# Attention logits by 64-row matmuls: key layout, head-to-bank assignment and the order of the logit products

A Trainium2 kernel in raw Bass, reviewed for correctness before it was run.

## The reference

~~~python
import math
import jax
import jax.numpy as jnp
from jax import lax
import numpy as np
D_MODEL = 1024
BATCH = 1
SEQ = 256
DEPTH = 2
N_A_LAYERS = DEPTH // 2
N_B_LAYERS = DEPTH - N_A_LAYERS
N_DENSE_LAYERS = (DEPTH + 1) // 2
N_MOE_LAYERS = DEPTH // 2
HGRN_EXPAND = 128
HGRN_HEADS = D_MODEL // HGRN_EXPAND
HGRN_DK = HGRN_EXPAND
HGRN_DV = D_MODEL // HGRN_HEADS
HGRN_CHUNK = 64
SWA_HEAD_DIM = 64
SWA_Q_HEADS = D_MODEL // SWA_HEAD_DIM
SWA_KV_HEADS = 4
SWA_GROUP = SWA_Q_HEADS // SWA_KV_HEADS
WINDOW = 128
REL_BUCKETS = 32
REL_MAX_DIST = 128
D_FF_DENSE = 2816
N_EXPERTS = 8
TOP_K = 2
D_FF_EXPERT = 3584
MOE_BLOCK = 256
NORM_EPS = 1e-6
kernel_name = 'hybrid_hgrn2_swa_yoco_moe'
def rmsnorm(x, gain):
    xf = x.astype(jnp.float32)
    y = xf * lax.rsqrt(jnp.mean(xf * xf, axis=-1, keepdims=True) + NORM_EPS)
    return (y * gain.astype(jnp.float32)).astype(x.dtype)
def hgrn2_mixer(hn, w_in, lb, g_norm, w_out):
    B, S, _ = hn.shape
    nc = S // HGRN_CHUNK
    proj = hn @ w_in
    q, f_raw, i_in, o_gate = jnp.split(proj, 4, axis=-1)
    lbf = lb.astype(jnp.float32)
    f = lbf + (1.0 - lbf) * jax.nn.sigmoid(f_raw.astype(jnp.float32))
    log_f = jnp.log(f)
    k = 1.0 - f
    def to_chunks(t, d):
        return t.astype(jnp.float32).reshape(B, nc, HGRN_CHUNK, HGRN_HEADS, d).transpose(1, 0, 3, 2, 4)
    qc = to_chunks(q, HGRN_DK)
    kc = to_chunks(k, HGRN_DK)
    vc = to_chunks(i_in, HGRN_DV)
    gc = to_chunks(log_f, HGRN_DK)
    causal = jnp.tril(jnp.ones((HGRN_CHUNK, HGRN_CHUNK), dtype=bool))
    def chunk_step(state, inp):
        qt, kt, vt, gt = inp
        b = jnp.cumsum(gt, axis=2)
        rel = b[:, :, :, None, :] - b[:, :, None, :, :]
        decay = jnp.exp(jnp.where(causal[:, :, None], rel, -jnp.inf))
        scores = jnp.einsum('bhtd,bhsd,bhtsd->bhts', qt, kt, decay)
        o = scores @ vt + jnp.einsum('bhtd,bhde->bhte', qt * jnp.exp(b), state)
        b_last = b[:, :, -1:, :]
        new_state = jnp.exp(b_last[:, :, 0, :])[..., None] * state + jnp.einsum(
            'bhsd,bhse->bhde', kt * jnp.exp(b_last - b), vt)
        return new_state, o
    s0 = jnp.zeros((B, HGRN_HEADS, HGRN_DK, HGRN_DV), jnp.float32)
    _, o = lax.scan(chunk_step, s0, (qc, kc, vc, gc))
    o = o.transpose(1, 0, 3, 2, 4).reshape(B, S, HGRN_HEADS, HGRN_DV)
    o = rmsnorm(o, g_norm).reshape(B, S, HGRN_HEADS * HGRN_DV)
    o = o * jax.nn.silu(o_gate.astype(jnp.float32))
    return o.astype(hn.dtype) @ w_out
def shared_kv(h, kv_norm, kv_w, k_gain):
    B, S, _ = h.shape
    nb = S // WINDOW
    hn = rmsnorm(h, kv_norm)
    kv = hn @ kv_w
    k, v = jnp.split(kv, 2, axis=-1)
    k = rmsnorm(k.reshape(B, S, SWA_KV_HEADS, SWA_HEAD_DIM), k_gain)
    v = v.reshape(B, S, SWA_KV_HEADS, SWA_HEAD_DIM)
    def band(t):
        tp = jnp.pad(t.astype(jnp.float32), ((0, 0), (WINDOW, 0), (0, 0), (0, 0)))
        tb = tp.reshape(B, nb + 1, WINDOW, SWA_KV_HEADS, SWA_HEAD_DIM)
        return jnp.concatenate([tb[:, :-1], tb[:, 1:]], axis=2)
    return band(k), band(v)
def rel_bucket(n):
    max_exact = REL_BUCKETS // 2
    nf = jnp.maximum(n, 1).astype(jnp.float32)
    large = max_exact + (jnp.log(nf / max_exact) / math.log(REL_MAX_DIST / max_exact)
                         * (REL_BUCKETS - max_exact)).astype(jnp.int32)
    large = jnp.minimum(large, REL_BUCKETS - 1)
    return jnp.where(n < max_exact, n, large)
def swa_attention(hn, k_band, v_band, w_q, q_gain, sink, rel_bias, w_o):
    B, S, _ = hn.shape
    nb = S // WINDOW
    q = (hn @ w_q).reshape(B, S, SWA_Q_HEADS, SWA_HEAD_DIM)
    q = rmsnorm(q, q_gain)
    qb = q.astype(jnp.float32).reshape(B, nb, WINDOW, SWA_KV_HEADS, SWA_GROUP, SWA_HEAD_DIM)
    scores = jnp.einsum('bnqkgd,bnskd->bnkgqs', qb, k_band) * (SWA_HEAD_DIM ** -0.5)
    qi = jnp.arange(WINDOW)[:, None]
    kj = jnp.arange(2 * WINDOW)[None, :]
    dist = qi + WINDOW - kj
    in_win = (dist >= 0) & (dist < WINDOW)
    bias = rel_bias.astype(jnp.float32)[rel_bucket(jnp.maximum(dist, 0))]
    bias = bias.transpose(2, 0, 1).reshape(SWA_KV_HEADS, SWA_GROUP, WINDOW, 2 * WINDOW)
    first_ok = (jnp.arange(nb)[:, None] > 0) | (jnp.arange(2 * WINDOW)[None, :] >= WINDOW)
    valid = in_win[None, :, :] & first_ok[:, None, :]
    logits = jnp.where(valid[None, :, None, None], scores + bias, -jnp.inf)
    sink_l = sink.astype(jnp.float32).reshape(SWA_KV_HEADS, SWA_GROUP)[None, None, :, :, None, None]
    m = jnp.maximum(jnp.max(logits, axis=-1, keepdims=True), sink_l)
    p = jnp.exp(logits - m)
    probs = p / (jnp.sum(p, axis=-1, keepdims=True) + jnp.exp(sink_l - m))
    out = jnp.einsum('bnkgqs,bnskd->bnqkgd', probs, v_band).reshape(B, S, SWA_Q_HEADS * SWA_HEAD_DIM)
    return out.astype(hn.dtype) @ w_o
def swiglu(hn, w_gate, w_up, w_down):
    return (jax.nn.silu(hn @ w_gate) * (hn @ w_up)) @ w_down
def moe_swiglu(hn, w_router, w_gate, w_up, w_down):
    B, S, D = hn.shape
    T = B * S
    A = T * TOP_K
    xt = hn.reshape(T, D)
    logits = (xt @ w_router).astype(jnp.float32)
    top_logit, top_idx = lax.top_k(logits, TOP_K)
    gates = jax.nn.softmax(top_logit, axis=-1)
    flat_e = top_idx.reshape(A)
    flat_tok = jnp.repeat(jnp.arange(T, dtype=jnp.int32), TOP_K)
    flat_g = gates.reshape(A)
    order = jnp.argsort(flat_e, stable=True)
    s_e = flat_e[order]
    s_tok = flat_tok[order]
    s_g = flat_g[order]
    counts = jnp.bincount(flat_e, length=N_EXPERTS)
    padded = (counts + MOE_BLOCK - 1) // MOE_BLOCK * MOE_BLOCK
    pad_end = jnp.cumsum(padded)
    pad_start = pad_end - padded
    grp_start = jnp.cumsum(counts) - counts
    dest = pad_start[s_e] + jnp.arange(A) - grp_start[s_e]
    m_pad = A + N_EXPERTS * MOE_BLOCK
    n_blk = m_pad // MOE_BLOCK
    row_tok = jnp.zeros((m_pad,), jnp.int32).at[dest].set(s_tok)
    row_g = jnp.zeros((m_pad,), jnp.float32).at[dest].set(s_g)
    blk_e = jnp.minimum(jnp.searchsorted(pad_end, jnp.arange(n_blk) * MOE_BLOCK, side='right'),
                        N_EXPERTS - 1)
    xs = xt[row_tok].reshape(n_blk, MOE_BLOCK, D)
    def expert_block(args):
        xb, e = args
        hid = jax.nn.silu(xb @ w_gate[e]) * (xb @ w_up[e])
        return hid @ w_down[e]
    yb = lax.map(expert_block, (xs, blk_e)).reshape(m_pad, D)
    y = jnp.zeros((T, D), hn.dtype).at[row_tok].add(
        (yb.astype(jnp.float32) * row_g[:, None]).astype(hn.dtype))
    return y.reshape(B, S, D)
def setup_inputs(seed: int = 0) -> dict:
    key = jax.random.key(seed)
    ks = jax.random.split(key, 24)
    D = D_MODEL
    f32 = jnp.float32
    def w(k, shape, fan_in):
        return jax.random.normal(k, shape, f32) * (fan_in ** -0.5)
    def gain(k, shape):
        return 1.0 + 0.05 * jax.random.normal(k, shape, f32)
    q_width = SWA_Q_HEADS * SWA_HEAD_DIM
    kv_width = 2 * SWA_KV_HEADS * SWA_HEAD_DIM
    return {
        'x': jax.random.normal(ks[0], (BATCH, SEQ, D), f32),
        'hgrn_w_in': w(ks[1], (N_A_LAYERS, D, 4 * D), D),
        'hgrn_lb': 0.1 * jax.random.normal(ks[2], (DEPTH + 1, D), f32),
        'hgrn_gnorm': gain(ks[3], (N_A_LAYERS, HGRN_DV)),
        'hgrn_w_out': w(ks[4], (N_A_LAYERS, D, D), D),
        'swa_w_q': w(ks[5], (N_B_LAYERS, D, q_width), D),
        'swa_q_gain': gain(ks[6], (N_B_LAYERS, SWA_HEAD_DIM)),
        'swa_sink': jax.random.normal(ks[7], (N_B_LAYERS, SWA_Q_HEADS), f32),
        'swa_w_o': w(ks[8], (N_B_LAYERS, q_width, D), q_width),
        'kv_norm': gain(ks[9], (D,)),
        'kv_w': w(ks[10], (D, kv_width), D),
        'k_gain': gain(ks[11], (SWA_HEAD_DIM,)),
        'rel_bias': 0.5 * jax.random.normal(ks[12], (REL_BUCKETS, SWA_Q_HEADS), f32),
        'attn_norm': gain(ks[13], (DEPTH, D)),
        'ffn_norm': gain(ks[14], (DEPTH, D)),
        'ffn_w_gate': w(ks[15], (N_DENSE_LAYERS, D, D_FF_DENSE), D),
        'ffn_w_up': w(ks[16], (N_DENSE_LAYERS, D, D_FF_DENSE), D),
        'ffn_w_down': w(ks[17], (N_DENSE_LAYERS, D_FF_DENSE, D), D_FF_DENSE),
        'moe_router': w(ks[18], (N_MOE_LAYERS, D, N_EXPERTS), D),
        'moe_w_gate': w(ks[19], (N_MOE_LAYERS, N_EXPERTS, D, D_FF_EXPERT), D),
        'moe_w_up': w(ks[20], (N_MOE_LAYERS, N_EXPERTS, D, D_FF_EXPERT), D),
        'moe_w_down': w(ks[21], (N_MOE_LAYERS, N_EXPERTS, D_FF_EXPERT, D), D_FF_EXPERT),
    }
def reference(x, hgrn_w_in, hgrn_lb, hgrn_gnorm, hgrn_w_out, swa_w_q, swa_q_gain, swa_sink,
              swa_w_o, kv_norm, kv_w, k_gain, rel_bias, attn_norm, ffn_norm, ffn_w_gate,
              ffn_w_up, ffn_w_down, moe_router, moe_w_gate, moe_w_up, moe_w_down):
    h = x
    lb_all = jnp.cumsum(jax.nn.softmax(hgrn_lb.astype(jnp.float32), axis=0), axis=0)
    k_band = None
    v_band = None
    for l in range(DEPTH):
        hn = rmsnorm(h, attn_norm[l])
        if l < N_A_LAYERS:
            a = l
            h = h + hgrn2_mixer(hn, hgrn_w_in[a], lb_all[l], hgrn_gnorm[a], hgrn_w_out[a])
        else:
            bi = l - N_A_LAYERS
            h = h + swa_attention(hn, k_band, v_band, swa_w_q[bi], swa_q_gain[bi], swa_sink[bi],
                                  rel_bias, swa_w_o[bi])
        hn = rmsnorm(h, ffn_norm[l])
        if l % 2 == 0:
            h = h + swiglu(hn, ffn_w_gate[l // 2], ffn_w_up[l // 2], ffn_w_down[l // 2])
        else:
            h = h + moe_swiglu(hn, moe_router[l // 2], moe_w_gate[l // 2], moe_w_up[l // 2],
                               moe_w_down[l // 2])
        if l == N_A_LAYERS - 1:
            k_band, v_band = shared_kv(h, kv_norm, kv_w, k_gain)
    return h
_drawn_inputs = setup_inputs
def setup_inputs(seed=0):
    import zlib
    import numpy as np
    out = dict(_drawn_inputs(seed))
    spreads = {}
    factors = {}
    for name, (base, spread) in spreads.items():
        noise = np.random.default_rng([zlib.crc32(name.encode()), seed]).standard_normal(out[name].shape)
        drawn = base * np.exp(spread * noise) if base else spread * noise
        out[name] = jnp.asarray(drawn.astype(out[name].dtype))
    for name, factor in factors.items():
        out[name] = (out[name] * factor).astype(out[name].dtype)
    return out
~~~

## The kernel before

This version passed the check below.

Parts that the change does not touch are left out, as marked.

~~~python
import math
from contextlib import ExitStack
import numpy as np
import concourse.bass as bass
from concourse import mybir
P = 128
D = 1024
KT = D // P
T = 256
TT = T // P
HEADS, HD = 8, 128
CH = 64
NCH = T // CH
QH, KVH, AD = 16, 4, 64
GRP = QH // KVH
WIN = 128
BUCKETS, MAX_DIST = 32, 128
FF = 2816
E, FE = 8, 3584
FKT = FE // P
EPS = 1e-6
MASKED = -1e30
CW = 2048
RAW, SPLIT = 6, 3
LEAD = 2
N_IN, N_OUT, N_FF, N_DOWN, N_K, N_Q, N_V, N_O = 16, 4, 2 * FF // 256, FF // 256, 1, 4, 1, 4
C_OUT = N_IN
C_FF = C_OUT + N_OUT
C_DOWN = C_FF + N_FF
C_KV = C_DOWN + N_DOWN
C_Q = C_KV + N_K
C_V = C_Q + N_Q
C_O = C_V + N_V
C_MOE = C_O + N_O
CAP, GRPS, GTOK = 96, 3, 32
SUPERS = ((0, 512), (2048, 384))
N_UP, N_DN = 4 * KT, FE // 256
UP_RING, DN_RING = RAW + 2, 7
MAX_ITEMS = 13
ROWS = 1408
ZERO_ROW = ROWS - 1
K_ID, K_ANTI, K_TRI, K_STRICT, K_IOTA, K_HOT, K_MASK, K_END = 0, 128, 256, 640, 768, 896, 1280, 1664
K_ZERO, K_ALL = K_END, K_END + D
# ... lines 44 to 66 left out
def build_program(nc, a, out):
    f32, f32r = mybir.dt.float32, mybir.dt.float32r
    i32, u32 = mybir.dt.int32, mybir.dt.uint32
    ALU, ACT, AX = mybir.AluOpType, mybir.ActivationFunctionType, mybir.AxisListType
    MUL, ADD, SUB = ALU.mult, ALU.add, ALU.subtract
# ... lines 72 to 97 left out
    scratch = nc.dram_tensor("bias_rows", [QH, 3 * P], f32, kind="Internal").ap()
    slot_rows = nc.dram_tensor("slot_rows", [ROWS, D], f32, kind="Internal").ap()
    x_rows = slot_rows.rearrange("r (q d) -> (r q) d", q=4)
    ctx = ExitStack()
    with ctx:
        def sb(stack, name, shape, dt=f32):
            return stack.enter_context(nc.sbuf_tensor(name, shape, dt))
        def sem(name):
            return ctx.enter_context(nc.semaphore(name))
# ... lines 107 to 149 left out
        og = sb(s, "og", [P, TT, D])
        sc = sb(s, "sc", [P, 2, 3 * P])
        mid = sb(s, "mid", [P, HEADS, NCH])
        tot = sb(s, "tot", [P, HEADS, NCH])
        dec = sb(s, "dec", [P, 6, HEADS])
        s.close()
        s = ExitStack()
        mid_hi = sb(s, "mid_hi", [P, FF // P, T], f32r)
        mid_lo = sb(s, "mid_lo", [P, FF // P, T], f32r)
        ff_silu = sb(s, "ff_silu", [P, 2, 512])
        ff_hid = sb(s, "ff_hid", [P, 2, 512])
        s.close()
        s = ExitStack()
        bias_rev = sb(s, "bias_rev", [P, QH, 2 * P])
        vt = sb(s, "vt", [P, TT, 256])
        kT = sb(s, "kT", [P, 2, KVH, T])
        aqT = sb(s, "aqT", [P, QH // 2, T])
        prs = [sb(s, "pr0", [P, 12, P])]
        pTs = [sb(s, "pT0", [P, 12, P])]
        kvs = ExitStack()
        kv_hi = sb(kvs, "kv_hi", [P, KT, T], f32r)
        kv_lo = sb(kvs, "kv_lo", [P, KT, T], f32r)
        kvs.close()
        pairs = ExitStack()
        prs.append(sb(pairs, "pr1", [P, 12, P]))
        pTs.append(sb(pairs, "pT1", [P, 12, P]))
        pairs.close()
        over_kv = sb(s, "over_kv", [P, 2 * KT * T])
        kk = pTs[0][:, 0:4, :].rearrange("p (t k) c -> p t (k c)", t=TT)
        ksq = prs[0][:, 0:4, :].rearrange("p (t k) c -> p t (k c)", t=TT)
        k2 = prs[0][:, 4:12, :].rearrange("p (t g) (i e) -> p t g i e", t=TT, i=2)
        mx = sb(s, "mx", [P, KVH, TT, GRP])
        negm = sb(s, "negm", [P, KVH, TT, GRP])
        sinkd = sb(s, "sinkd", [P, KVH, TT, GRP])
        rsum = sb(s, "rsum", [P, KVH, TT, GRP])
        s.close()
        dense.close()
# ... lines 187 to 227 left out
        banks = [ctx.enter_context(nc.psum_tensor(f"bank{i}", [P, 512], f32)) for i in range(8)]
# ... lines 229 to 271 left out
        lb_exp = sem("lb_exp")
        ln_ready = sem("ln_ready")
        rel_ready = sem("rel_ready")
        exp_ready = sem("exp_ready")
        q_scaled = sem("q_scaled")
        expk_ready = sem("expk_ready")
        dec_ready = sem("dec_ready")
        decays = sem("decays")
        hgrn_ready = sem("hgrn_ready")
        keep_ready = sem("keep_ready")
        og_ready = sem("og_ready")
        y_ready = sem("y_ready")
        o_done = sem("o_done")
        sq_ready = sem("sq_ready")
        ssq_ready = sem("ssq_ready")
        keys_zeroed = sem("keys_zeroed")
        silu_ready = sem("silu_ready")
        hid_ready = sem("hid_ready")
        mid_rounded = sem("mid_rounded")
        mid_split = sem("mid_split")
        kv_out = sem("kv_out")
        logits_full = sem("logits_full")
        negm_ready = sem("negm_ready")
        exps_ready = sem("exps_ready")
        probs_ready = sem("probs_ready")
        hn_ready = sem("hn_ready")
        logit_full = sem("logit_full")
        lgT_ready = sem("lgT_ready")
        mask_ready = sem("mask_ready")
        rank_full = sem("rank_full")
        gap_ready = sem("gap_ready")
        gap_exp = sem("gap_exp")
        routed = sem("routed")
        first_sel = sem("first_sel")
        up_full = [sem(f"up_full{i}") for i in range(UP_RING)]
        dn_full = [sem(f"dn_full{i}") for i in range(DN_RING)]
        up_used = sem("up_used")
        dn_used = sem("dn_used")
# ... lines 310 to 339 left out
        LOGIT_BANKS = ([banks[2], banks[3], banks[0]], [banks[4], banks[5], banks[1]])
        OUT_BANKS = [[banks[2], banks[3]], [banks[0], banks[4]]]
        TURN_ATT = 2 + HEADS + 4 + TT + 4 + 4 * KVH
        GROUPS = ((0, 0), (0, 1), (1, 0), (1, 1))
        FRESH_1 = [banks[4], banks[5], banks[2], banks[3]]
        FRESH_2 = {(0, 0): banks[6], (0, 1): banks[7], (1, 0): banks[4], (1, 1): banks[5]}
        LO_FFN, LO_KV, LO_Q = 4, 8, 12
        END_BANKS = [banks[1], banks[2], banks[5], banks[0]]
        TURN0 = TURN_ATT + 4
        @block.sync
        def _(sp):
# ... lines 351 to 361 left out
            for c, src in enumerate(stream):
# ... lines 363 to 365 left out
                if c == C_FF + 4:
                    rows = a["moe_router"][0].rearrange("(q m c i) e -> q m i c e", m=4, c=4, i=GTOK)
                    for m in range(4):
                        part = router[GTOK * m:GTOK * m + GTOK, :, :].rearrange("p (c q) e -> p q c e", c=4)
                        for q in range(2):
                            sp.dma_start(part[:, q], rows[q, m]).then_inc(router_loaded, 16)
                if c >= RAW:
                    sp.wait_ge(split_ready, c - RAW + 1)
# ... lines 374 to 426 left out
            sp.wait_ge(stored, 16 * TT * 2)
        @block.gpsimd
        def _(pool):
            own = [0]
# ... lines 431 to 434 left out
            def inverse_root(i):
                pool.wait_ge(stats_ready, TT * i)
                mine = tok_rstd[:, i - 1, :]
                then(nc.gpsimd.tensor_scalar(mine, tok_sum[:, i - 1, :], 1.0 / D, EPS, MUL, ADD))
                nc.gpsimd.tensor_tensor(mine, mine, minus_half[:, :], ALU.pow).then_inc(rstd_ready, 1)
            then(nc.gpsimd.memset(minus_half[:, :], -0.5))
            inverse_root(1)
            keep = xs[:, :, :].rearrange("p t d -> p (t d)")
            then(nc.gpsimd.memset(keep, 1.0))
            nc.gpsimd.memset(keep.rearrange("p (c s) -> p c s", s=CH)[:, :, 0:1], 0.0).then_inc(keep_ready, 1)
            pool.wait_ge(proj_free, N_IN - 8)
            for t in range(TT):
                g = og[:, t, :].rearrange("p (h e) -> p h e", e=HD)
                nc.gpsimd.tensor_tensor(g, g, gnorm[:, :].unsqueeze(1).to_broadcast([P, HEADS, HD]), MUL).then_inc(og_ready, 1)
            inverse_root(2)
            inverse_root(3)
            nc.gpsimd.memset(kT[:, :, :, :].rearrange("p i g t -> p (i g t)"), 0.0).then_inc(keys_zeroed, 1)
            inverse_root(4)
            pool.wait_ge(chunk_used, C_MOE)
            nc.gpsimd.memset(yb[:, :], 0.0).then_inc(yb_ready, 1)
            pool.wait_ge(slots_ready, 1)
            pool.wait_ge(rows_zeroed, 16)
            for t in range(TT):
                for i in range(2):
                    for c in range(4):
                        pool.wait_ge(up_used, 8 * t + 4 * i + c + 1)
                        pool.sem_inc(pool_pace, 1)
                        to = bass.IndirectOffsetOnAxis(ap=slot[:, t, i, c:c + 1], axis=0)
                        nc.gpsimd.indirect_dma_start(out=x_rows, out_offset=to, in_=xs[:, t, 256 * c:256 * c + 256],
                                                     in_offset=None).then_inc(spread[t][i], 16)
            pool.wait_ge(routed, 1)
            n_before = pool.value_load(items[0:1, 17:18], min_val=E - 1, max_val=MAX_ITEMS - 1)
# ... lines 467 to 469 left out
            for t in range(TT):
                for i in range(2):
                    at = bass.IndirectOffsetOnAxis(ap=early_slot[:, t, i:i + 1], axis=0)
                    nc.gpsimd.indirect_dma_start(out=early[:, t, i, :], out_offset=None, in_=slot_rows, in_offset=at).then_inc(fetched[t][i], 16)
            for i in range(2):
                for t in range(TT):
                    pool.wait_ge(fetched[t][i], 16)
                    rows = early[:, t, i, :]
                    then(nc.gpsimd.tensor_scalar(rows, rows, gate[:, t, i:i + 1], None, MUL))
                    if i:
                        pool.wait_ge(early_added, t + 1)
                    nc.gpsimd.tensor_tensor(h[:, t, :], h[:, t, :], rows, ADD).then_inc(early_added, 1)
        @block.scalar
        def _(act):
# ... lines 484 to 495 left out
            def round_to(c_last):
                while nxt[0] <= c_last:
                    c = nxt[0]
                    round_chunk(c, c % RAW, 16 * (c // RAW + 1), c % SPLIT)
                    nxt[0] += 1
            def head_roots(at, n, width, count):
                act.wait_ge(ssq_ready, count)
                nc.scalar.activation(rstd[:, at:at + n], ssq[:, at:at + n], ACT.Sqrt, bias=eps[:, :], scale=1.0 / width).then_inc(root_ready, 1)
            def norm_stats(i, tiles=range(TT)):
                for t in tiles:
# ... lines 506 to 516 left out
            def turn_split(hi):
                for u in range(4):
                    act.wait_ge(turned, ta[0] + 1)
                    bank = turn[ta[0] % 2]
                    nc.scalar.activation(hi[:, 2 * u:2 * u + 2, :], bank[:, :].rearrange("p (k t) -> p k t", k=2),
# ... lines 522 to 542 left out
            half_chunk = lambda buf, part: buf[:, 0, 1024 * part:1024 * part + 1024]
            act.wait_ge(turn_free, 1)
            round_x((0, 1))
            act.wait_ge(first_full, 16)
# ... lines 547 to 553 left out
            act.wait_ge(lb_logit, 1)
            nc.scalar.activation(lb[:, 0:3, :], lb[:, 0:3, :], ACT.Exp).then_inc(lb_exp, 1)
            round_to(LEAD - 1)
            ta[0] += 2
            flatT = lambda buf: buf[:, :, :].rearrange("p h t -> p (h t)")
            for c in range(N_IN):
# ... lines 560 to 572 left out
                if part == 0:
                    act.wait_ge(feat_free, c + 1)
                    rows = fT[:, 2 * i:2 * i + 2, :].rearrange("p h t -> p (h t)")
                    nc.scalar.activation(rows, rows, ACT.Sigmoid).then_inc(f_sigmoid, 1)
                elif part >= 2:
                    dst = val if part == 2 else og
# ... lines 579 to 585 left out
                if c == 8:
                    act.wait_ge(rel_ready, 1)
                    nc.scalar.activation(flatT(eT), flatT(gT), ACT.Exp).then_inc(exp_ready, 1)
                if c == 10:
                    act.wait_ge(q_scaled, 1)
                    nc.scalar.activation(flatT(eT), flatT(gT), ACT.Exp, scale=-1.0).then_inc(expk_ready, 1)
                    act.wait_ge(decays, 1)
                    nc.scalar.activation(dec[:, :, :], dec[:, :, :], ACT.Exp).then_inc(dec_ready, 1)
            nc.scalar.activation(warm[:, :], eps[:, :], ACT.Sqrt)
            for i in range(2):
# ... lines 596 to 629 left out
            rows = bass.AP(tensor=scratch.tensor, offset=first.offset, ap=[[1, P], [3 * P, QH], [1, 2 * P]])
            act.dma_start(bias_rev[:, :, :], rows).then_inc(bias_loaded, 16)
            round_to(C_Q + 1)
            act.wait_ge(chunk_used, C_KV + 1)
# ... lines 634 to 642 left out
            def query_roots(half):
                for t in range(TT):
# ... lines 645 to 648 left out
                    nc.scalar.activation(xs[:, t, 512 * half:512 * half + 512], banks[2 + 2 * half + t][:, :],
                                         ACT.Square, scale=tok_rstd[:, 2, t:t + 1]).then_inc(sq_ready, 1)
                head_roots(QH * half, QH, AD, 4 + 1 + TT * (half + 1))
            round_to(C_Q + 3)
            query_roots(0)
# ... lines 654 to 657 left out
            def att_round(g):
                use = ta[0] + 4 * g + 3
                act.wait_ge(turned, use + 1)
                nc.scalar.activation(ht_hi[:, 2 * g:2 * g + 2, :],
                                     turn[use % 2][:, :].rearrange("p (k t) -> p k t", k=2), ACT.Copy).then_inc(turn_hi, 1)
            for g in range(KVH):
                if g >= 2:
                    att_round(g - 2)
                act.wait_ge(negm_ready, g + 1)
                pr = prs[g % 2]
                l = LOGIT_BANKS[g % 2]
                for hh in range(GRP):
                    nc.scalar.activation(pr[:, hh, :], l[0][:, P * hh:P * hh + P], ACT.Exp, bias=negm[:, g, 0, hh:hh + 1],
                                         accum_out=rsum[:, g, 0, hh:hh + 1])
                for hh in range(GRP):
                    ins = nc.scalar.activation(pr[:, 4 + 2 * hh:6 + 2 * hh, :].rearrange("p k c -> p (k c)"),
                                               l[1 + hh // 2][:, 256 * (hh % 2):256 * (hh % 2) + 256], ACT.Exp,
                                               bias=negm[:, g, 1, hh:hh + 1], accum_out=rsum[:, g, 1, hh:hh + 1])
                nc.scalar.activation(sinkd[:, g, :, :], sinkd[:, g, :, :], ACT.Exp).then_inc(exps_ready, 1)
                if g == 0:
                    act.wait_ge(chunk_used, C_V + 1)
                    for t in range(TT):
                        nc.scalar.activation(vt[:, t, :], banks[1][:, 256 * t:256 * t + 256], ACT.Copy,
                                             scale=tok_rstd[:, 2, t:t + 1]).then_inc(kv_out, 1)
            att_round(KVH - 2)
            round_to(C_O + 3)
            att_round(KVH - 1)
            ta[0] += 4 * KVH
            assert ta[0] == TURN_ATT
            round_to(C_MOE - 1)
            norm_stats(3)
            ta[0] += 4
            act.wait_ge(gap_ready, 1)
            nc.scalar.activation(gate[:, :, 1:2], gate[:, :, 1:2], ACT.Exp).then_inc(gap_exp, 1)
            nc.scalar.activation(warm[:, :], eps[:, :], ACT.Silu)
            assert ta[0] == TURN0 and nxt[0] == C_MOE
            act.wait_ge(routed, 1)
            n_items = act.value_load(items[0:1, 16:17], min_val=E, max_val=MAX_ITEMS)
            with act.Fori(0, n_items) as n:
                for sup, (_, w) in enumerate(SUPERS):
                    act.wait_ge(up_used, n * N_UP + (2 * sup + 1) * KT)
                    if sup:
# ... lines 700 to 712 left out
        def _(dve):
# ... lines 714 to 740 left out
            def turn_rest(hi, lo):
                for u in range(4):
                    dve.wait_ge(turn_hi, rounded[0] + 1)
                    bank = turn[td[0] % 2]
                    nc.vector.tensor_tensor(lo[:, 2 * u:2 * u + 2, :], bank[:, :].rearrange("p (k t) -> p k t", k=2),
                                            plain(hi[:, 2 * u:2 * u + 2, :]), SUB).then_inc(turn_free, 1)
                    td[0] += 1
                    rounded[0] += 1
            def turn_copy(dst, part=None):
                dve.wait_ge(turned, td[0] + 1)
                src = turn[td[0] % 2][:, :] if part is None else turn[td[0] % 2][:, 0:part]
                if len(dst.shape) == 3:
                    src = src.rearrange("p (a b) -> p a b", a=dst.shape[1])
                nc.vector.tensor_copy(dst, src).then_inc(turn_free, 1)
                td[0] += 1
            def add_part(c, done, group, bank, scale):
# ... lines 757 to 768 left out
            turn_copy(cols[:, :], 64)
            dve.wait_ge(turn_free, 1)
            def rest_x(pairs):
                for u in pairs:
# ... lines 773 to 801 left out
            def mask_scores(hd):
                dve.wait_ge(turned, td[0] + 1)
                if hd >= 2:
                    dve.wait_ge(o_done, hd - 1)
                nc.vector.tensor_tensor(sc[:, hd % 2, :], turn[td[0] % 2][:, 0:3 * P], const[:, K_TRI:K_TRI + 3 * P],
                                        MUL).then_inc(turn_free, 1)
                td[0] += 1
            flatT = lambda buf: buf[:, :, :].rearrange("p h t -> p (h t)")
# ... lines 810 to 815 left out
            for c in range(N_IN):
# ... lines 817 to 822 left out
                if c == 2:
                    dve.wait_ge(turned, td[0] + 1)
                    nc.vector.tensor_tensor(bias_row[:, :], turn[td[0] % 2][0:QH, 0:3 * P], const[0:QH, K_MASK:K_MASK + 3 * P],
                                            ADD).then_inc(bias_made, 1)
                    dve.wait_ge(bias_made, 1)
                    then(nc.vector.tensor_scalar(qgain[:, :], qgain[:, :], AD ** -0.5, None, MUL))
                    nc.vector.tensor_tensor(kgain[:, :], kgain[:, :], qgain[:, :], MUL).then_inc(turn_free, 1)
                    td[0] += 1
                if c < 4:
# ... lines 832 to 877 left out
            def head_sums(n):
                b = 2 * (n % 2) + n // 2
                dve.wait_ge(sq_ready, n + 1)
                nc.vector.tensor_reduce(ssq[:, 4 * n:4 * n + 4],
                                        eT[:, 2 * b:2 * b + 2, :].rearrange("p h t -> p (h t)").rearrange("p (n e) -> p n e", e=HD),
                                        AX.X, ADD).then_inc(ssq_ready, 1)
            for hd in range(4, HEADS):
                mask_scores(hd)
# ... lines 886 to 962 left out
            kflat = kk[:, :, :].rearrange("p t c -> p (t c)")
            nc.vector.tensor_reduce(ssq[:, 0:TT * KVH], heads(ksq[:, :, :].rearrange("p t c -> p (t c)")), AX.X, ADD).then_inc(ssq_ready, 1)
            dve.wait_ge(root_ready, 3)
            then(nc.vector.reciprocal(rstd[:, 0:TT * KVH], rstd[:, 0:TT * KVH]))
            then(nc.vector.tensor_tensor(heads(kflat), heads(kflat), rstd[:, 0:TT * KVH].unsqueeze(2).to_broadcast([P, TT * KVH, AD]), MUL))
            for i in range(2):
                nc.vector.tensor_tensor(k2[:, :, :, i, :].rearrange("p t g e -> p (t g) e"), heads(kflat),
                                        kgain[:, :].unsqueeze(1).to_broadcast([P, TT * KVH, AD]), MUL).then_inc(keys_ready, 1)
            rest_to(C_Q + 3)
            def query_sums(half):
                for t in range(TT):
                    dve.wait_ge(sq_ready, 4 + TT * half + t + 1)
                    at = QH * half + 8 * t
                    nc.vector.tensor_reduce(ssq[:, at:at + 8], heads(xs[:, t, 512 * half:512 * half + 512]), AX.X, ADD).then_inc(ssq_ready, 1)
            def query_norms(half):
                dve.wait_ge(root_ready, 4 + half)
                both = rstd[:, QH * half:QH * half + QH]
                then(nc.vector.reciprocal(both, both))
                for t in range(TT):
                    at = QH * half + 8 * t
                    part = rstd[:, at:at + 8]
                    then(nc.vector.tensor_scalar(part, part, tok_rstd[:, 2, t:t + 1], None, MUL))
                    nc.vector.tensor_tensor(heads(xs[:, t, 512 * half:512 * half + 512]), heads(banks[2 + 2 * half + t][:, :]),
                                            part.unsqueeze(2).to_broadcast([P, 8, AD]), MUL).then_inc(q_normed, 1)
            query_sums(0)
            query_norms(0)
            dve.wait_ge(keys_zeroed, 1)
            for t in range(TT):
                dve.wait_ge(turned, td[0] + 1)
                for i in range(2):
                    rows = slice(AD * i, AD * i + AD)
                    ins = nc.vector.tensor_copy(kT[rows, i, :, P * t:P * t + P],
                                                turn[td[0] % 2][rows, :].rearrange("p (g c) -> p g c", g=KVH))
                ins.then_inc(turn_free, 1)
                td[0] += 1
            for t in range(TT):
                turn_copy(aqT[:, 0:4, P * t:P * t + P])
            rest_to(C_O)
            query_sums(1)
            query_norms(1)
            def largest(g):
                l = LOGIT_BANKS[g % 2]
                dve.wait_ge(logits_full, 3 * g + 1)
                then(nc.vector.reduce_max(mx[:, g, 0, :], l[0][:, :].rearrange("p (h k) -> p h k", h=4), axis=AX.X))
                for i in range(2):
                    dve.wait_ge(logits_full, 3 * g + 2 + i)
                    then(nc.vector.reduce_max(mx[:, g, 1, 2 * i:2 * i + 2], l[1 + i][:, :].rearrange("p (h k) -> p h k", h=2), axis=AX.X))
                snk = sink[:, GRP * g:GRP * g + GRP].unsqueeze(1).to_broadcast([P, TT, GRP])
                then(nc.vector.tensor_tensor(mx[:, g, :, :], mx[:, g, :, :], snk, ALU.max))
                nc.vector.tensor_tensor(sinkd[:, g, :, :], snk, mx[:, g, :, :], SUB)
                nc.vector.tensor_scalar(negm[:, g, :, :], mx[:, g, :, :], -1.0, None, MUL).then_inc(negm_ready, 1)
            def normalise(g):
                pr = prs[g % 2]
                dve.wait_ge(exps_ready, g + 1)
                then(nc.vector.tensor_tensor(rsum[:, g, :, :], rsum[:, g, :, :], sinkd[:, g, :, :], ADD))
                then(nc.vector.reciprocal(rsum[:, g, :, :], rsum[:, g, :, :]))
                nc.vector.tensor_tensor(pr[:, 0:4, :], pr[:, 0:4, :], rsum[:, g, 0, :].unsqueeze(2).to_broadcast([P, 4, P]),
                                        MUL).then_inc(probs_ready, 1)
                p1 = pr[:, 4:12, :].rearrange("p (h k) c -> p h (k c)", k=2)
                nc.vector.tensor_tensor(p1, p1, rsum[:, g, 1, :].unsqueeze(2).to_broadcast([P, 4, 2 * P]), MUL).then_inc(probs_ready, 1)
            def att_rest(g):
                dve.wait_ge(turn_hi, rounded[0] + 1)
                nc.vector.tensor_tensor(ht_lo[:, 2 * g:2 * g + 2, :], turn[td[0] % 2][:, :].rearrange("p (k t) -> p k t", k=2),
                                        plain(ht_hi[:, 2 * g:2 * g + 2, :]), SUB).then_inc(turn_free, 1)
                rounded[0] += 1
                td[0] += 1
            largest(0)
            for t in range(TT):
                turn_copy(aqT[:, 4:8, P * t:P * t + P])
            rest_to(C_O + 1)
            normalise(0)
# ... lines 1034 to 1169 left out
        def _(pe):
            tp = [0]
            ident = const[:, K_ID:K_ID + P]
            def product(dst, st, mv, first, last):
                nc.tensor.matmul(dst, st[0], mv[0], start=first, stop=False)
                nc.tensor.matmul(dst, st[0], mv[1], start=False, stop=False)
                return nc.tensor.matmul(dst, st[1], mv[0], start=False, stop=last)
            def turn_bank():
                if tp[0] >= 2:
                    pe.wait_ge(turn_free, tp[0] - 1)
                bank = turn[tp[0] % 2]
                tp[0] += 1
                return bank
            def turn_rows(rows, quarters=range(4)):
                for u in quarters:
                    bank = turn_bank()
                    for k in range(2):
                        for t in range(TT):
                            kt = 2 * u + k
                            ins = nc.tensor.transpose(bank[:, 256 * k + P * t:256 * k + P * t + P],
                                                      rows(t)[:, P * kt:P * kt + P], ident)
                    ins.then_inc(turned, 1)
            def turn_fresh(t, half, at):
                pe.wait_ge(h_part, at + 2 * t + half + 1)
                bank = FRESH_2[(t, half)]
                for k in range(4):
# ... lines 1196 to 1204 left out
            def split_since(since, kt):
                if since is not None and kt % 2 == 0:
                    pe.wait_ge(turn_free, since + kt // 2 + 1)
            def to_features(c, bank, hi, lo, fresh=None):
                if c > 0:
# ... lines 1210 to 1223 left out
                ins.then_inc(chunk_used, 1)
            def to_rows(c, width, kts, k0, n_k, hi, lo, dst, since=None, tell=False, fresh=None, then_turn=None):
                pe.wait_ge(split_ready, c + 1)
                wh, wl = split_view(w_hi, c, width), split_view(w_lo, c, width)
# ... lines 1228 to 1252 left out
            pe.wait_ge(vecs_loaded, 16 * 4)
            nc.tensor.transpose(turn_bank()[:, 0:64], vecs[:, :], const[0:64, K_ID:K_ID + 64]).then_inc(turned, 1)
            for t in range(TT):
                pe.wait_ge(x_loaded[t], 16)
# ... lines 1257 to 1273 left out
            for c in range(14):
# ... lines 1275 to 1277 left out
                if c == 1:
                    pe.wait_ge(consts_loaded, 16)
                    pe.wait_ge(params_loaded, 16 * 7)
                    nc.tensor.matmul(turn_bank()[0:QH, 0:3 * P], rel[:, :], const[0:BUCKETS, K_HOT:K_HOT + 3 * P],
                                     start=True, stop=True).then_inc(turned, 1)
            pe.wait_ge(hgrn_ready, 1)
            def scores(hd):
# ... lines 1285 to 1295 left out
                whole(0, P + CH, CH, key(2), later(2, 3, 1))
                whole(CH, P, P, key(3), qT[:, hd, P:T]).then_inc(turned, 1)
            def readout(hd):
                pe.wait_ge(turn_free, score_use[hd])
                at = HD * (hd % 4)
                d0 = banks[hd // 4][:, at:at + HD]
# ... lines 1302 to 1305 left out
                nc.tensor.matmul(d1, s_[:, 2 * P:3 * P], v0, start=True, stop=False)
                nc.tensor.matmul(d1, s_[:, P:2 * P], v1, start=False, stop=True).then_inc(o_done, 1)
            score_use = []
            scores(0)
# ... lines 1310 to 1324 left out
            for i in range(N_OUT):
                to_rows(C_OUT + i, D, 2, 2 * i, KT, ht_hi, ht_lo, lambda t, q: banks[2 * t + q][:, :], since, "parts",
                        then_turn=0 if i == N_OUT - 1 else None)
            for b in range(FF // 256):
                if b >= 2:
                    pe.wait_ge(hid_ready, b - 1)
                for i in range(2):
                    to_features(C_FF + 2 * b + i, banks[2 * (b % 2) + i], ht_hi, ht_lo,
                                {0: LO_FFN + 3, 4: LO_FFN + 4} if b + i == 0 else None)
                    if b + i == 0:
                        spread_row(1)
            down_bank = [[banks[4], banks[5]], [banks[2], banks[3]]]
            for i in range(N_DOWN):
                pe.wait_ge(mid_split, i + 1)
                to_rows(C_DOWN + i, D, 2, 2 * i, FF // P, mid_hi, mid_lo, lambda t, q: down_bank[t][q][:, :], None, "parts",
                        then_turn=4 if i == N_DOWN - 1 else None)
            logit_banks = ((0, 0, GRP), (1, 0, 2), (1, 2, GRP))
            def biases(g, b):
                t, first, last = logit_banks[b]
                nc.tensor.matmul(LOGIT_BANKS[g % 2][b][:, :], const[:, K_ANTI:K_ANTI + P],
                                 bias_rev[:, GRP * g + first:GRP * g + last, 2 * P - P * (t + 1):2 * P],
                                 start=True, stop=False)
            two_tiles = lambda bank: lambda t, q: bank[:, 256 * t:256 * t + 256]
            def queries(i):
                half, part = divmod(i, 2)
                to_rows(C_Q + i, 512, 4, 4 * part, KT, ht_hi, ht_lo, lambda t, q: banks[2 + 2 * half + t][:, :], None, "tile",
                        fresh={(t, 0): LO_Q + 2 * t + part + 1 for t in range(TT)} if half == 0 else None)
            queries_turned = []
            def turn_queries(half):
                for t in range(TT):
                    pe.wait_ge(q_normed, TT * half + t + 1)
                    bank = turn_bank()
                    for k in range(4):
                        ins = nc.tensor.transpose(bank[:, P * k:P * k + P], xs[:, t, P * (4 * half + k):P * (4 * half + k) + P], ident)
                    ins.then_inc(turned, 1)
                queries_turned.append(tp[0])
            to_rows(C_KV, 256, KT, 0, KT, kv_hi, kv_lo, two_tiles(banks[0]),
                    fresh={(t, 4 * half): LO_KV + 2 * t + half + 1 for t, half in GROUPS})
            for i in range(N_Q - 1):
                queries(i)
            pe.wait_ge(keys_ready, 2)
            for t in range(TT):
                bank = turn_bank()
                for g in range(KVH):
                    ins = nc.tensor.transpose(bank[:, P * g:P * g + P], k2[:, t, g, :, :].rearrange("p i e -> p (i e)"), ident)
                ins.then_inc(turned, 1)
            turn_queries(0)
            queries(N_Q - 1)
            def logits(g):
                if g >= 2:
                    pe.wait_ge(exps_ready, g - 1)
                for b, (t, first, last) in enumerate(logit_banks):
                    seen = P * (t + 1)
                    if b == 2 and g < 2:
                        pe.wait_ge(kv_out, (2 + g) * TT)
                    biases(g, b)
                    if g % 2 == 0:
                        pe.wait_ge(turn_free, queries_turned[g // 2] - (TT - 1 - t))
                    for hh in range(first, last):
                        head = GRP * g + hh
                        ins = nc.tensor.matmul(LOGIT_BANKS[g % 2][b][:, seen * (hh - first):seen * (hh - first) + seen],
                                               aqT[:, head // 2, P * t:P * t + P], kT[:, hh % 2, g, 0:seen],
                                               start=False, stop=hh == last - 1)
                    ins.then_inc(logits_full, 1)
            def turn_probs(g):
                for u in range(3):
                    bank = turn_bank()
                    pe.wait_ge(probs_ready, 2 * g + (1 if u == 0 else 2))
                    for k in range(4):
                        ins = nc.tensor.transpose(bank[:, P * k:P * k + P], prs[g % 2][:, 4 * u + k, :], ident)
                    ins.then_inc(turned, 1)
                return tp[0]
            def attend(g, turned_by):
                pT = pTs[g % 2]
                pe.wait_ge(turn_free, turned_by)
                bank = turn_bank()
                for hh in range(GRP):
                    row, at = AD * (hh % 2), 256 * (hh // 2)
                    v = [vt[:, t, AD * g:AD * g + AD] for t in range(TT)]
                    d = bank[row:row + AD, at:at + 2 * P]
                    nc.tensor.matmul(d[:, 0:P], v[0], pT[:, hh, :], start=True, stop=True)
                    nc.tensor.matmul(d[:, P:2 * P], v[0], pT[:, 4 + 2 * hh, :], start=True, stop=False)
                    ins = nc.tensor.matmul(d[:, P:2 * P], v[1], pT[:, 5 + 2 * hh, :], start=False, stop=True)
                ins.then_inc(turned, 1)
            pe.wait_ge(bias_loaded, 16)
            logits(0)
# ... lines 1411 to 1414 left out
            def project_out(i):
                pe.wait_ge(turn_free, attended[i])
                to_rows(C_O + i, D, 2, 2 * i, KT, ht_hi, ht_lo, lambda t, q: OUT_BANKS[t][q][:, :], None, "parts")
            for g in range(KVH):
# ... lines 1419 to 1425 left out
                if g == KVH - 2:
                    pe.wait_ge(exps_ready, KVH)
                    project_out(0)
            assert tp[0] == TURN_ATT
# ... lines 1430 to 1432 left out
            for u in range(4 + 1):
# ... lines 1434 to 1436 left out
                if u >= 1:
                    pe.wait_ge(turn_free, since + u)
                    if u == 1:
                        pe.wait_ge(router_loaded, 16 * 8)
# ... lines 1441 to 1455 left out
            nc.tensor.matmul(r[2], every, m[0], start=True, stop=False)
            nc.tensor.matmul(r[2], every, m[1], start=False, stop=True).then_inc(rank_full, 1)
            def gather(j):
                for t in range(TT):
# ... lines 1460 to 1515 left out
            for t in range(TT):
                for half in range(2):
                    nc.tensor.matmul(END_BANKS[2 * t + half][:, :], end_selT[:, P * t:P * t + P], yb[:, 512 * half:512 * half + 512],
                                     start=True, stop=True).then_inc(end_full, 1)
_INS = ["x", "hgrn_w_in", "hgrn_lb", "hgrn_gnorm", "hgrn_w_out", "swa_w_q", "swa_q_gain", "swa_sink", "swa_w_o",
        "kv_norm", "kv_w", "k_gain", "rel_bias", "attn_norm", "ffn_norm", "ffn_w_gate", "ffn_w_up", "ffn_w_down",
        "moe_router", "moe_w_gate", "moe_w_up", "moe_w_down"]
def kernel(**inputs):
# ... lines 1524 to 1528 left out
    aps = {name: nc.dram_tensor(f"in_{name}", v.shape, mybir.dt.from_np(v.dtype), kind="ExternalInput").ap()
           for name, v in arrays.items()}
    out = nc.dram_tensor("out", (1, T, D), mybir.dt.float32, kind="ExternalOutput").ap()
# ... lines 1532 to 1535 left out
~~~

## The change

Each attention head contracts over only 64 dimensions. The keys are therefore stored once per group, with a copy in each half of the partitions, instead of in two zero-padded tensors. An even head multiplies on rows 0-63 of the tensor engine and an odd head on rows 64-127, so neighbouring products can overlap. For the second query tile the even heads go to one PSUM bank and the odd heads to another. The products are ordered so that the two row halves work in different banks, with `even_rows` holding back the odd heads that share the first tile's bank.

~~~diff
--- before.py
+++ after.py
@@ -161,9 +161,9 @@
         s.close()
         s = ExitStack()
         bias_rev = sb(s, "bias_rev", [P, QH, 2 * P])
         vt = sb(s, "vt", [P, TT, 256])
-        kT = sb(s, "kT", [P, 2, KVH, T])
+        kT = sb(s, "kT", [P, KVH, T])
         aqT = sb(s, "aqT", [P, QH // 2, T])
         prs = [sb(s, "pr0", [P, 12, P])]
         pTs = [sb(s, "pT0", [P, 12, P])]
         kvs = ExitStack()
@@ -283,15 +283,15 @@
         y_ready = sem("y_ready")
         o_done = sem("o_done")
         sq_ready = sem("sq_ready")
         ssq_ready = sem("ssq_ready")
-        keys_zeroed = sem("keys_zeroed")
         silu_ready = sem("silu_ready")
         hid_ready = sem("hid_ready")
         mid_rounded = sem("mid_rounded")
         mid_split = sem("mid_split")
         kv_out = sem("kv_out")
         logits_full = sem("logits_full")
+        even_rows = sem("even_rows")
         negm_ready = sem("negm_ready")
         exps_ready = sem("exps_ready")
         probs_ready = sem("probs_ready")
         hn_ready = sem("hn_ready")
@@ -447,9 +447,8 @@
                 g = og[:, t, :].rearrange("p (h e) -> p h e", e=HD)
                 nc.gpsimd.tensor_tensor(g, g, gnorm[:, :].unsqueeze(1).to_broadcast([P, HEADS, HD]), MUL).then_inc(og_ready, 1)
             inverse_root(2)
             inverse_root(3)
-            nc.gpsimd.memset(kT[:, :, :, :].rearrange("p i g t -> p (i g t)"), 0.0).then_inc(keys_zeroed, 1)
             inverse_root(4)
             pool.wait_ge(chunk_used, C_MOE)
             nc.gpsimd.memset(yb[:, :], 0.0).then_inc(yb_ready, 1)
             pool.wait_ge(slots_ready, 1)
@@ -670,9 +669,9 @@
                     nc.scalar.activation(pr[:, hh, :], l[0][:, P * hh:P * hh + P], ACT.Exp, bias=negm[:, g, 0, hh:hh + 1],
                                          accum_out=rsum[:, g, 0, hh:hh + 1])
                 for hh in range(GRP):
                     ins = nc.scalar.activation(pr[:, 4 + 2 * hh:6 + 2 * hh, :].rearrange("p k c -> p (k c)"),
-                                               l[1 + hh // 2][:, 256 * (hh % 2):256 * (hh % 2) + 256], ACT.Exp,
+                                               l[1 + hh % 2][:, 256 * (hh // 2):256 * (hh // 2) + 256], ACT.Exp,
                                                bias=negm[:, g, 1, hh:hh + 1], accum_out=rsum[:, g, 1, hh:hh + 1])
                 nc.scalar.activation(sinkd[:, g, :, :], sinkd[:, g, :, :], ACT.Exp).then_inc(exps_ready, 1)
                 if g == 0:
                     act.wait_ge(chunk_used, C_V + 1)
@@ -985,29 +984,22 @@
                     nc.vector.tensor_tensor(heads(xs[:, t, 512 * half:512 * half + 512]), heads(banks[2 + 2 * half + t][:, :]),
                                             part.unsqueeze(2).to_broadcast([P, 8, AD]), MUL).then_inc(q_normed, 1)
             query_sums(0)
             query_norms(0)
-            dve.wait_ge(keys_zeroed, 1)
-            for t in range(TT):
-                dve.wait_ge(turned, td[0] + 1)
-                for i in range(2):
-                    rows = slice(AD * i, AD * i + AD)
-                    ins = nc.vector.tensor_copy(kT[rows, i, :, P * t:P * t + P],
-                                                turn[td[0] % 2][rows, :].rearrange("p (g c) -> p g c", g=KVH))
-                ins.then_inc(turn_free, 1)
-                td[0] += 1
+            for t in range(TT):
+                turn_copy(kT[:, :, P * t:P * t + P])
             for t in range(TT):
                 turn_copy(aqT[:, 0:4, P * t:P * t + P])
             rest_to(C_O)
             query_sums(1)
             query_norms(1)
             def largest(g):
                 l = LOGIT_BANKS[g % 2]
-                dve.wait_ge(logits_full, 3 * g + 1)
+                for i in (1, 0):
+                    dve.wait_ge(logits_full, 3 * g + 2 - i)
+                    then(nc.vector.reduce_max(mx[:, g, 1, i:GRP:2], l[1 + i][:, :].rearrange("p (h k) -> p h k", h=2), axis=AX.X))
+                dve.wait_ge(logits_full, 3 * g + 3)
                 then(nc.vector.reduce_max(mx[:, g, 0, :], l[0][:, :].rearrange("p (h k) -> p h k", h=4), axis=AX.X))
-                for i in range(2):
-                    dve.wait_ge(logits_full, 3 * g + 2 + i)
-                    then(nc.vector.reduce_max(mx[:, g, 1, 2 * i:2 * i + 2], l[1 + i][:, :].rearrange("p (h k) -> p h k", h=2), axis=AX.X))
                 snk = sink[:, GRP * g:GRP * g + GRP].unsqueeze(1).to_broadcast([P, TT, GRP])
                 then(nc.vector.tensor_tensor(mx[:, g, :, :], mx[:, g, :, :], snk, ALU.max))
                 nc.vector.tensor_tensor(sinkd[:, g, :, :], snk, mx[:, g, :, :], SUB)
                 nc.vector.tensor_scalar(negm[:, g, :, :], mx[:, g, :, :], -1.0, None, MUL).then_inc(negm_ready, 1)
@@ -1337,13 +1329,13 @@
             for i in range(N_DOWN):
                 pe.wait_ge(mid_split, i + 1)
                 to_rows(C_DOWN + i, D, 2, 2 * i, FF // P, mid_hi, mid_lo, lambda t, q: down_bank[t][q][:, :], None, "parts",
                         then_turn=4 if i == N_DOWN - 1 else None)
-            logit_banks = ((0, 0, GRP), (1, 0, 2), (1, 2, GRP))
+            logit_banks = ((0, slice(0, GRP)), (1, slice(0, GRP, 2)), (1, slice(1, GRP, 2)))
             def biases(g, b):
-                t, first, last = logit_banks[b]
+                t, heads = logit_banks[b]
                 nc.tensor.matmul(LOGIT_BANKS[g % 2][b][:, :], const[:, K_ANTI:K_ANTI + P],
-                                 bias_rev[:, GRP * g + first:GRP * g + last, 2 * P - P * (t + 1):2 * P],
+                                 bias_rev[:, GRP * g:GRP * g + GRP, :][:, heads, 2 * P - P * (t + 1):2 * P],
                                  start=True, stop=False)
             two_tiles = lambda bank: lambda t, q: bank[:, 256 * t:256 * t + 256]
             def queries(i):
                 half, part = divmod(i, 2)
@@ -1372,21 +1364,31 @@
             queries(N_Q - 1)
             def logits(g):
                 if g >= 2:
                     pe.wait_ge(exps_ready, g - 1)
-                for b, (t, first, last) in enumerate(logit_banks):
-                    seen = P * (t + 1)
+                for b in range(3):
                     if b == 2 and g < 2:
                         pe.wait_ge(kv_out, (2 + g) * TT)
                     biases(g, b)
-                    if g % 2 == 0:
-                        pe.wait_ge(turn_free, queries_turned[g // 2] - (TT - 1 - t))
-                    for hh in range(first, last):
-                        head = GRP * g + hh
-                        ins = nc.tensor.matmul(LOGIT_BANKS[g % 2][b][:, seen * (hh - first):seen * (hh - first) + seen],
-                                               aqT[:, head // 2, P * t:P * t + P], kT[:, hh % 2, g, 0:seen],
-                                               start=False, stop=hh == last - 1)
-                    ins.then_inc(logits_full, 1)
+                if g % 2 == 0:
+                    pe.wait_ge(turn_free, queries_turned[g // 2])
+                def one_head(t, hh, told, by):
+                    head, seen = GRP * g + hh, P * (t + 1)
+                    rows = slice(AD * (hh % 2), AD * (hh % 2) + AD)
+                    bank, at = (0, P * hh) if t == 0 else (1 + hh % 2, 2 * P * (hh // 2))
+                    ins = nc.tensor.matmul(LOGIT_BANKS[g % 2][bank][:, at:at + seen], aqT[rows, head // 2, P * t:P * t + P],
+                                           kT[rows, g, 0:seen], start=False, stop=told)
+                    if by is not None:
+                        ins.then_inc(by, 1)
+                one_head(0, 0, False, None)
+                one_head(1, 1, False, None)
+                one_head(0, 2, False, even_rows)
+                one_head(1, 3, True, logits_full)
+                one_head(1, 0, False, None)
+                pe.wait_ge(even_rows, g + 1)
+                one_head(0, 1, False, None)
+                one_head(1, 2, True, logits_full)
+                one_head(0, 3, True, logits_full)
             def turn_probs(g):
                 for u in range(3):
                     bank = turn_bank()
                     pe.wait_ge(probs_ready, 2 * g + (1 if u == 0 else 2))
~~~

## The check

The check is the build for the chip, then a run in the instruction-level simulator with its race detector on. The run must end, and the outputs must be finite and agree with the reference within bounds. The ways it can end:

A. it passes
B. a data race: two accesses to the same memory (SBUF, PSUM or DRAM) that nothing orders, a PSUM bank conflict among them
C. a semaphore race: a wait that different increments can meet, or an increment or clear that is not ordered with a wait and can change what the wait sees
D. deadlock or hang: instructions wait on each other for ever, whether the build finds the cycle, the simulator stops, or the run times out
E. NaN or inf turns up in an output or on the way
F. wrong values: finite, but they differ from the reference by more than the check allows
G. a read of memory that was never written or still holds another tile's data, or an access out of bounds
H. the build refuses the kernel: no space, an operand or instruction that the hardware rules do not allow, or a check of the builder such as low-precision accumulation
I. the chip stops the program with an error

## The review, before the run

**Row tiles against PSUM banks.** The Trainium skill's PSUM page says that two row tiles must not write one bank × quadrant at once. With T for query tile and H for head, the eight products run as follows:

| # | T,H | rows | bank | increments |
|---|---|---|---|---|
| 1 | 0,0 | low | 0 | |
| 2 | 1,1 | high | 2 | |
| 3 | 0,2 | low | 0 | `even_rows` |
| 4 | 1,3 | high | 2 | `logits_full` |
| 5 | 1,0 | low | 1 | |
| 6 | 0,1 | high | 0 | |
| 7 | 1,2 | low | 1 | `logits_full` |
| 8 | 0,3 | high | 0 | `logits_full` |

Only bank 0 is written from both halves. `pe.wait_ge(even_rows, g + 1)` stands between products 3 and 6. There is one increment per group, so the values 1 to 4 match the waits. Every other possible overlap is between different banks. The bias matmuls use all 128 rows and come first.

**`logits_full`.** There are three increments per group, in the order bank 2, bank 1, bank 0. `largest` waits for `3g+1` and reads `l[2]`, for `3g+2` and reads `l[1]`, then for `3g+3` and reads `l[0]`. Products 7 and 8 sit on different row halves, so this relies on matmuls completing in program order, which the skill's TensorE page states. The old `attend` already relies on it across column tiles, with one increment on its last matmul.

**Accumulation.** Each bias matmul covers a whole bank with `start=True`, and all heads follow with `start=False`. `stop` falls on the last product in each bank (4, 7 and 8).

**Layout.**
- Bank `1 + hh % 2`, column `256 * (hh // 2)`, agrees in `one_head`, in the ACT exponentials, in the bias slices `slice(0, GRP, 2)` and `slice(1, GRP, 2)`, and in `mx[:, g, 1, i:GRP:2]`.
- `k2` holds two equal copies, so its transpose puts the key on both partition halves.
- `aqT` holds head 2j on the low rows and head 2j+1 on the high rows, so the row slices match.
- `turn_copy` splits 512 columns into 4 × 128 for `kT`, and both token tiles are written before use. The zeros are no longer needed.

**Waits that moved.** All three biases now precede the heads, so `logits(1)` waits for `kv_out >= 6` before any of its heads. The `vt` copies behind that count need `exps_ready` work for group 0 and `chunk_used >= C_V + 1`. Neither needs `logits(1)`, so there is no cycle. `turn_free >= queries_turned[g // 2]` is the same last value as before and covers keys and queries. Banks 2 and 3 are free through `q_normed`. Group 2 is held by `exps_ready`.

**Dropped `keys_zeroed`.** DVE now writes `kT` after `turned`, and PE has finished the down projection by then. The Pool statistic in `tok_rstd[:, 2]` already reaches DVE through the ACT roots.

**Addresses, the least trusted place.** `kT` shrinks from 8 KiB to 4 KiB per partition, so every later buffer of that phase moves down 4 KiB. `kv_hi` moves from 46-54 to 42-50 KiB from the phase base, while `mid_lo` spans 22-44. So `kv_hi[:, 0:2]` now lies exactly on `mid_lo[:, 20:22]`, which the last down chunk reads.

The token columns coincide too. The write for tile t is safe if PE transposes (t, 0) only after product (t, 1) of that chunk. Turning a part before issuing the next one would only stall PE on `h_part`, so this order is likely, but the lines are not shown.

The old code let PE read tile 0 of `aqT` while DVE wrote tile 1, so the race check tells interleaved columns apart.

The MoE buffers that reuse the dense space now lie over different attention buffers. Their load waits are not shown either. A wait tuned to the old addresses would give a race.

**Build.** Operands start at partition 0 or 64, and both operands of each product agree. The stepped slices have two elements each. Semaphore count is unchanged and the attention phase's SBUF use falls.

**Numerics.** The same sums are formed without the zero terms.

Chances: A 64, B 18, C 4, D 3, E 1, F 3, G 2, H 4, I 1.

Forecast: A

## The result

The version passed the check. It also gave the right result on a Trainium2 chip.

## An earlier try

An earlier version of this change failed with a data race:

~~~text
PsumBankConflict: PSUM bank conflict (core 0): PE WRITE(bank2) and the earlier PE WRITE(bank2) both use PSUM bank 2, partitions 0-31, and nothing orders them: the earlier instruction is PE instruction #2508 and engine PE is only synchronized with PE instructions through #2478. PSUM collision: two Tensor Engine matmuls from different row tiles (stationary operands at SBUF partitions 0 and 64, tiling mode 64x128) write the same PSUM bank quadrant (partitions 0-127 and 0-127) without ordering. The PE array runs different row tiles of one tiling mode concurrently; on trn2 this is NRT error 1004 (PSUM_COLLISION) at 4 or more fp32 columns per matmul and silently wrong sums at 1-2 columns. Order the two with a semaphore wait, or put them on different banks. (neuron-cc's scheduler fences such pairs, in a pass concourse does not run; Tile serializes the accesses to each PSUM bank.)
Prior Instruction I-4905 :  PE Matmult out=[dt.float32@bank2_set+256:[[512, 128], [1, 128]]] in=[dt.float32@kT_set:[[1024, 64], [1, 128]], dt.float32@aqT_set+256:[[2048, 64], [1, 128]]] start_tensor_calc=False stop_tensor_calc=False tile_size=(64, 128) tile_position=(0, 0) 
[cut]
~~~

From that version to this one:

~~~diff
--- before.py
+++ after.py
@@ -284,18 +284,19 @@
         o_done = sem("o_done")
         sq_ready = sem("sq_ready")
         ssq_ready = sem("ssq_ready")
         silu_ready = sem("silu_ready")
         hid_ready = sem("hid_ready")
         mid_rounded = sem("mid_rounded")
         mid_split = sem("mid_split")
         kv_out = sem("kv_out")
         logits_full = sem("logits_full")
+        even_rows = sem("even_rows")
         negm_ready = sem("negm_ready")
         exps_ready = sem("exps_ready")
         probs_ready = sem("probs_ready")
         hn_ready = sem("hn_ready")
         logit_full = sem("logit_full")
         lgT_ready = sem("lgT_ready")
         mask_ready = sem("mask_ready")
         rank_full = sem("rank_full")
         gap_ready = sem("gap_ready")
@@ -1364,34 +1365,35 @@
             def logits(g):
                 if g >= 2:
                     pe.wait_ge(exps_ready, g - 1)
                 for b in range(3):
                     if b == 2 and g < 2:
                         pe.wait_ge(kv_out, (2 + g) * TT)
                     biases(g, b)
                 if g % 2 == 0:
                     pe.wait_ge(turn_free, queries_turned[g // 2])
-                def one_head(t, hh, told):
+                def one_head(t, hh, told, by):
                     head, seen = GRP * g + hh, P * (t + 1)
                     rows = slice(AD * (hh % 2), AD * (hh % 2) + AD)
                     bank, at = (0, P * hh) if t == 0 else (1 + hh % 2, 2 * P * (hh // 2))
                     ins = nc.tensor.matmul(LOGIT_BANKS[g % 2][bank][:, at:at + seen], aqT[rows, head // 2, P * t:P * t + P],
                                            kT[rows, g, 0:seen], start=False, stop=told)
-                    if told:
-                        ins.then_inc(logits_full, 1)
-                one_head(0, 0, False)
-                one_head(1, 1, False)
-                one_head(0, 2, False)
-                one_head(1, 3, True)
-                one_head(1, 0, False)
-                one_head(0, 1, False)
-                one_head(1, 2, True)
-                one_head(0, 3, True)
+                    if by is not None:
+                        ins.then_inc(by, 1)
+                one_head(0, 0, False, None)
+                one_head(1, 1, False, None)
+                one_head(0, 2, False, even_rows)
+                one_head(1, 3, True, logits_full)
+                one_head(1, 0, False, None)
+                pe.wait_ge(even_rows, g + 1)
+                one_head(0, 1, False, None)
+                one_head(1, 2, True, logits_full)
+                one_head(0, 3, True, logits_full)
             def turn_probs(g):
                 for u in range(3):
                     bank = turn_bank()
                     pe.wait_ge(probs_ready, 2 * g + (1 if u == 0 else 2))
                     for k in range(4):
                         ins = nc.tensor.transpose(bank[:, P * k:P * k + P], prs[g % 2][:, 4 * u + k, :], ident)
                     ins.then_inc(turned, 1)
                 return tp[0]
             def attend(g, turned_by):
~~~

## Which parts matter

Each of these was run through the same check:

- the change without its part at lines 1005 to 1345 (from `dve.wait_ge(logits_full, 3 * g + 1)`) of the kernel before: failed with a data race ("PsumBankConflict: PSUM bank conflict (core 0): DVE READ(bank2) and the earlier PE WRITE(bank2) both use PSUM bank 2, partitions 0-31, and nothing orders them: the earlier instruction is PE instruction #2513 and engine DVE is only synchronized with PE instructions through #2509. Two engines may not access one 2048-byte PSUM bank within the same 32-partition quadrant at the same time, reads included and whether or not their bytes overlap (here partitions 0-127 on PE and 0-127 on DVE): the bank is one single-ported RAM per partition and the hardware does no")
- the change without its part at lines 1376 to 1388 (from `for b, (t, first, last) in enumerate(logit_banks):`) of the kernel before: was refused by the build ("ValueError: not enough values to unpack (expected 3, got 2) /   line 1524, in kernel: build_program(nc, aps, out) /   line 1161, in build_program: @block.tensor")

## Why

**Bank 0 of each group, written from both row halves.** This was the riskiest place, and the earlier try decides it. That try issued the same eight products in the same order without `even_rows`, and it failed with a PE-against-PE conflict on bank 2. `LOGIT_BANKS[0][0]` is `banks[2]`.

The prior instruction in the message writes `bank2_set+256` from `aqT_set+256` and `kT_set`, at `tile_position=(0, 0)`. Column 256 is `P * hh` with hh = 2, offset 256 in `aqT` is `head // 2` = 1, and offset 0 in `kT` is g = 0. So it is `one_head(0, 2)` of group 0, on the low rows. The later instruction is cut off. By the code's order, the first high-row write to that bank afterwards is `one_head(0, 1)`. The message gives PE as synchronized only through #2478, and the earlier write is #2508. Issue order on one engine therefore did not count as an order between the two row halves.

The final version puts the increment on `one_head(0, 2, False, even_rows)`, the group's last low-row write to that bank. `pe.wait_ge(even_rows, g + 1)` stands directly before `one_head(0, 1, False, None)`. Each group adds one increment, so the waits for 1 to 4 cannot be met by an earlier group. `one_head(0, 3, ...)` shares the high rows and the bank with `one_head(0, 1, ...)`, so it needs no wait of its own. Putting the increment on `one_head(0, 0, ...)` would leave `one_head(0, 2, ...)` uncovered (not run).

**The other two banks.** `1 + hh % 2` sends even heads to one bank and odd heads to the other, so each is written by heads of one row half only. The old contiguous split would have put one even and one odd head in each (not run in that form).

**The reader's waits.** The three increments now come in the order bank 2, bank 1, bank 0 of the group. `largest` follows that order: `3 * g + 2 - i` for i = 1, then i = 0, and `3 * g + 3` for `l[0]`.

The run with the old `largest` shows what a mismatch does. DVE read bank2 after `3 * g + 1` and was synchronized only through #2509, while PE wrote that bank at #2513. If #2509 is the fourth product, the first to raise `logits_full`, then #2513 is the eighth, `one_head(0, 3, ...)`, which does write that bank. The old part also held the old `biases`, whose contiguous heads do not match the new columns. The race was reported first, so that effect was not seen.

**Layout.** Head hh of tile 1 sits at bank `1 + hh % 2`, column `256 * (hh // 2)`, in `one_head`, the exponentials, the bias slices and `mx[:, g, 1, i:GRP:2]`. `k2` holds two equal copies, so `kT[rows, g, 0:seen]` has the key on either half. The passing outputs support this. No run left out the exponentials' index alone.

**Start and end of the groups.** All three biases now precede the heads, so in group 1 every head waits for `kv_out` of 6. The old code had the same wait inside `logits(1)`, before its last bank. The V product therefore already had to come earlier on PE.

**Not settled.** `kT` is 4 KiB smaller per partition, and `kv_hi[:, 0:2]` now appears to share addresses with `mid_lo[:, 20:22]`. The run reported no race there, but the ordering lines are left out, so the mechanism is unknown. The build refusal (`expected 3, got 2`) shows only that the old loop cannot unpack the new `logit_banks`.

## On a chip

The pass leaves open whether products on different row halves finish in issue order, on which the counts of `logits_full` depend; the Trainium skill's TensorE page states that they do, and the correct result on a Trainium2 chip agrees. Whether the neighbouring products really overlap, and how much time that saves, is shown by nothing here.

## The review in hindsight

The review was right, and the table of products with row half and bank decided it. From that table it drew "Only bank 0 is written from both halves" and checked that `pe.wait_ge(even_rows, g + 1)` stands between products 3 and 6. The earlier try failed at just that pair, as far as the cut message shows. Its check of `largest` against the order bank 2, bank 1, bank 0 is confirmed by the run with the old waits.

One step gives two grounds of unequal weight. "The bias matmuls use all 128 rows and come first" names full height and a position in issue order, and the earlier try shows that issue order alone does not satisfy the detector between row tiles. The bias products are full-height, while the message speaks of "different row tiles of one tiling mode". That distinction, not their position, takes them out of this message's rule.

The place it trusted least, the shifted addresses, gave no fault in this run. It rightly left the ordering there open, since the lines are not shown.

## What to carry to other kernels

When a matmul is split so that neighbouring products use different rows of the array, list each product with its row half and its PSUM bank. Where one bank × quadrant is written from both halves in one tiling mode, check that at each change of half a wait that covers the last write from the one half, or an explicit drain, stands before the next write from the other, because issue order on the tensor engine is not enough. When the order in which banks are finished changes, reorder the reader's waits with it: the run with the old waits raced at once.
